# A change to a kernel

A Trainium2 kernel in raw Bass. Each change is traced through the code before it is run; then its result is given, and at the end why.

## The inputs

From the reference program:

~~~python
D_MODEL = 1024
BATCH = 1
SEQ = 256
DEPTH = 2
N_MEM = 256
HEAD_DIM = 64
MIX_WIDTH = 3 * D_MODEL // 4
MIX_HEADS = MIX_WIDTH // HEAD_DIM
MEM_HEADS = 4
MEM_WIDTH = MEM_HEADS * HEAD_DIM
NSA_KV_GROUPS = 4
NSA_GROUP_SIZE = MIX_HEADS // NSA_KV_GROUPS
KV_WIDTH = NSA_KV_GROUPS * HEAD_DIM
CMP_BLOCK = 32
CMP_STRIDE = 16
CMP_HIDDEN = 2 * HEAD_DIM
SEL_BLOCK = 64
SEL_TOPN = 16
WINDOW = 512
NSA_Q_BLOCK = 64
FORCE_SCORE = 1.0e4
NSA_IN = MIX_WIDTH + 6 * KV_WIDTH + 3 * MIX_HEADS + MEM_WIDTH
DECAY_LORA = 64
ICLR_LORA = 64
GATE_LORA = 160
RW_SHIFT = 3 * MIX_WIDTH + DECAY_LORA + ICLR_LORA + GATE_LORA
RW_IN = RW_SHIFT + MEM_WIDTH
GN_EPS = 64e-5
FFN_HIDDEN = -(-8 * D_MODEL // (3 * 256)) * 256
N_NSA = (DEPTH + 1) // 2
N_RWKV = DEPTH // 2
RMS_EPS = 1e-6
NEG_INF = -1e30
DEPTH_2 = 1
CHUNK = 128
N_SGU_GROUPS = 8
SGU_WIDTH = D_MODEL
SGU_GROUP_DIM = SGU_WIDTH // N_SGU_GROUPS
N_HEADS = 8
HEAD_DIM_2 = 128
ATTN_WIDTH = N_HEADS * HEAD_DIM_2
Q_BLOCK = 128
def setup_inputs(seed=0):
    out = dict(first_inputs(seed))
    for name, value in second_inputs(seed + 1).items():
        if name != "x":
            out[name + "_2"] = value
    return out
def setup_inputs(seed=0):
    import zlib
    import numpy as np
    out = dict(_drawn_inputs(seed))
    spreads = {}
    factors = {'norm_mem': 7.099,
     'rw_w2': 50.981,
     'rw_k_k': 24.576,
     'rw_lnx_b': 14.573,
     'nsa_gate_b': 3.416,
     'rw_a2': 3.084,
     'rw_k_a': 6.412,
     'rw_lnx_w': 7.101}
    for name, (base, spread) in spreads.items():
        noise = np.random.default_rng([zlib.crc32(name.encode()), seed]).standard_normal(out[name].shape)
        drawn = base * np.exp(spread * noise) if base else spread * noise
        out[name] = __import__('jax').numpy.asarray(drawn.astype(out[name].dtype))
    for name, factor in factors.items():
        out[name] = (out[name] * factor).astype(out[name].dtype)
    return out
~~~

## The kernel

This version passes the check below. Parts that the changes do not touch are left out, as marked.

~~~python
import math
from contextlib import ExitStack
import numpy as np
import concourse.bass as bass
from concourse import mybir
F32 = mybir.dt.float32
F32R = mybir.dt.float32r
ALU = mybir.AluOpType
ACT = mybir.ActivationFunctionType
AX = mybir.AxisListType
P = 128
D = 1024
S = 256
QT = S // P
# ... lines 15 to 18 left out
R = H // G
MH = 4
# ... lines 21 to 24 left out
CH = 64
NT = H * DH // P
EPS = 1e-6
GN_EPS = 64e-5
MERGES = (2, 4, 8, 16, 32)
# ... lines 30 to 45 left out
SLOPES = alibi_slopes(H)
# ... lines 47 to 49 left out
def shape_constants():
    i = np.arange(P)[:, None]
    t = np.arange(P)[None, :]
    parts = {}
# ... lines 54 to 65 left out
    for qt in range(QT):
# ... lines 67 to 75 left out
    for qt in range(QT):
# ... lines 77 to 86 left out
    at, cols = {}, 0
    for name, a in parts.items():
        at[name] = (cols, a.shape[1])
        cols += a.shape[1]
    return at, np.ascontiguousarray(np.concatenate([np.asarray(a, np.float32) for a in parts.values()], 1))
VEC = {}
# ... lines 93 to 95 left out
    VEC[_n] = (sum(k for _, k in VEC.values()), _k)
# ... lines 97 to 102 left out
def build(nc, T, out, ctx):
# ... lines 104 to 106 left out
    def sem(name):
        if name not in sems:
            sems[name] = ctx.enter_context(nc.semaphore(name))
        return sems[name]
# ... lines 111 to 113 left out
    def place(name, n, at=None, dtype=F32):
# ... lines 115 to 130 left out
    vec = place("vec", P)
# ... lines 132 to 138 left out
    zshift = place("zshift", 2 * 2 * (S + 1))
    zdelta = place("zdelta", 2 * S)
    small = place("small", 512)
# ... lines 142 to 157 left out
    fm = (tiles(act_hi), tiles(act_lo))
# ... lines 159 to 162 left out
    ident = C("ident")
    def V(name, i):
        if name == "block2":
            return gain2[:, i:i + 1]
        o, _ = VEC[name]
        return vec[:, o + i:o + i + 1]
# ... lines 169 to 174 left out
    small_at = [0]
# ... lines 176 to 205 left out
    cmp_w1 = memory[1].rearrange("p (v l e) -> p v l e", v=2, l=CMP_BLOCK // 2)
    gates = tiny(QT * 3 * H).rearrange("p (q c) -> p q c", q=QT)
    rsum = tiny(2 * 12).rearrange("p (u q) -> p u q", q=QT)
# ... lines 209 to 214 stand in the diff
    ssq = tiny(2 * 10).rearrange("p (r q) -> p r q", q=QT)
    rms = tiny(2 * 10).rearrange("p (r q) -> p r q", q=QT)
    c_cmp = tiny(24)
# ... lines 218 to 222 left out
    mem_fm = tuple(tiles(place(f"mem_{part}", KT * S, MEM + m * KT * S, F32R)) for m, part in enumerate(("hi", "lo")))
# ... lines 224 to 231 left out
    def sc(pr, us):
        if isinstance(us, int):
            us = slice(us, us + 1)
        part, first = (sc_parts[pr][0], 0) if us.start < 8 else (sc_parts[pr][1], 8)
# ... lines 236 to 243 left out
    kk, r_fm = ar[:, 0], ar[:, 1]
    b_fm = iclr = heads_fm()
    k_fm = kraw = heads_fm()
    v_fm = heads_fm()
    g_fm = heads_fm()
    bonus = heads_fm()
    AFTER = arena_at[0]
    sg, csum, e_in = heads_fm(), heads_fm(), heads_fm()
    lora = take(3 * S).rearrange("p (i t) -> p i t", i=3)
    cross = take(QT * 256).rearrange("p (q c) -> p q c", q=QT)
    knorm = take(S)
    assert arena_at[0] <= ARENA - 4 * H * DH
    e_neg = rows_tm[:, 0:NT * S].rearrange("p (i t) -> p i t", i=NT)
# ... lines 257 to 263 left out
    p_end = tiny(NT * 4).rearrange("p (i c) -> p i c", i=NT)
# ... lines 265 to 298 left out
    bank = [ctx.enter_context(nc.psum_tensor(f"bank{i}", [P, 512], F32)) for i in range(8)]
    number, uses, slots = {}, {}, []
    turn_of, fills, lower = [0, 0], [0] * 8, [3]
    def unit(name, banks=1, slot=None, upper=False, at=None):
        number[name] = len(number)
        uses[name] = []
        for n in range(banks):
            if at is not None:
                uses[name].append((at + n, fills[at + n]))
                fills[at + n] += 1
                continue
            b = 4 + turn_of[1] % 4 if upper else turn_of[0] % lower[0]
            turn_of[upper] += 1
            uses[name].append((b, fills[b]))
            fills[b] += 1
        if slot:
            slots.append((name, slot))
# ... lines 316 to 371 left out
    for j in Z_ORDER:
        if j == "qm1":
            unit("qm1", 1, slot_cols(rw, 2592, 2848))
        else:
            unit(f"z{j}", 1, slot_cols(rw, j * 256, j * 256 + (256 if j < 10 else P)))
        if j == 9:
            unit("scale_z", upper=True)
        if j == 3:
            for i in range(3):
                unit(f"w2_{i}"), unit(f"a2_{i}")
        if j == 5:
            for i in range(3):
# ... lines 384 to 393 stand in the diff
    def merge_units(kind, pr, s):
        for gi in range(3):
            if kind == "e":
                unit(f"e{pr}_{s}_{gi}", at=4 + turn_e[0] % 2)
                turn_e[0] += 1
            else:
                unit(f"{kind}{pr}_{s}_{gi}", at=turn_t[0] % 2)
# ... lines 401 to 405 left out
    def z_units(c):
        unit(f"z{c}c", 2, at=6)
    def u_units(c):
        unit(f"u{c}c_0", at=6), unit(f"u{c}c_1", at=7)
    def late_units(c):
        if c < 3:
            unit(f"h{c}c", at=2)
        unit(f"o{c}c", at=3)
    CHAIN_SLOTS = {("e", 2): ("u", 0), ("t", 2): ("late", 0), ("e", 4): ("z", 1), ("t", 4): ("u", 1), ("e", 8): ("late", 1),
                   ("t", 8): ("z", 2)}
# ... lines 416 to 427 stand in the diff
            for kind in ("e", "t"):
                merge_units(kind, pr, s)
                if pr and (kind, s) in CHAIN_SLOTS:
# ... lines 431 to 434 left out
    def out_row(j):
        unit(f"wo1_{j}", 4 if j == 3 else 0, slot_rows(T["w_o"][1], j), at=4)
# ... lines 437 to 494 left out
    unit_done = sem("unit_done")
    slot_landed = [sem(f"slot_landed{r}") for r in range(RING)]
    bank_free = [sem(f"bank_free{b}") for b in range(8)]
    def bank_of(name, i=0):
        return bank[uses[name][i][0]]
    def filled(name):
        return unit_done, number[name] + 1
    def evacuated(name, i=0):
        b, before = uses[name][i]
        return bank_free[b], before + 1
    def counter(name):
        return {"step": name, "counts": {}, "last": None}
    def tick(own, name=None):
        name = name or own["step"]
        own["counts"][name] = own["counts"].get(name, 0) + 1
        own["last"] = (sem(name), own["counts"][name])
        return sem(name)
    def freed(own, name, i=0):
        b, before = uses[name][i]
        own["last"] = (bank_free[b], before + 1)
        return bank_free[b]
    def last(own):
        return own["last"]
# ... lines 518 to 520 left out
    STAGES = {"mem1": range(0, 4), "fox": range(4, 12)}
# ... lines 522 to 555 left out
        src = T[name]
# ... lines 557 to 566 left out
    def _(sp):
        sp.dma_start(x_tm, T["x"][0].rearrange("(q p) c -> p q c", p=P)).then_inc(sem("x_in"), 16)
        sp.wait_ge(sem("vec_zero"), 1)
        for dst, src in vec_loads[1::2]:
            sp.dma_start(dst, src).then_inc(sem("vec_in"), 16)
        for n, (name, loads) in enumerate(slots):
            if n >= RING:
                sp.wait_ge(sem("lo_ready"), PIECES * (n - RING + 1))
            if name == "f0_in4":
                sp.wait_ge(*filled("f0_in0"))
# ... lines 577 to 580 left out
            if name == "f1_in4":
                sp.wait_ge(unit_done, number["f1_in0"] + 1)
# ... lines 583 to 595 left out
        for i in range(4):
            sp.wait_ge(sem("post_added"), 5 + i)
            qt, half = divmod(i, 2)
            c = slice(half * 512, (half + 1) * 512)
# ... lines 600 to 602 left out
    def _(pool):
        own = counter("pool_step")
        pool.memset(bn[:, 0:1], 1.0).then_inc(tick(own), 1)
# ... lines 606 to 614 stand in the diff
                for gi in range(3):
                    if li:
                        pool.wait_ge(*filled(f"e{pr}_{MERGES[li - 1]}_{gi}"))
                    elif pr:
                        pool.wait_ge(*filled(f"e0_32_{gi}"))
                    pool.tensor_tensor(
                        cms[gi], sc(pr, slice(gi * 4, gi * 4 + 4))[:, :, 0, :],
                        C(f"merge{s}").unsqueeze(1).to_broadcast((P, 4, CH)), ALU.mult).then_inc(tick(own, "merge_part"), 1)
    @block.tensor
    def _(pe):
        def begin(name):
            for b, before in uses.get(name, ()):
                if before:
                    pe.wait_ge(bank_free[b], before)
# ... lines 629 to 637 left out
        def fm_unit(name, act, half=None):
            if half != 1:
                begin(name)
            n = width[name] // KT
            w = split(name, KT)
            for c in range(0, n, P):
                if half is not None and half != c // P:
                    continue
                for k in range(KT):
                    if c == 0:
                        tile_ready(k)
                        if k % (KT // PIECES) == 0:
                            piece(name, k // (KT // PIECES))
                    ins = product(bank_of(name)[0:min(n, P), c * 2:c * 2 + S], [a[:, k, c:min(c + P, n)] for a in w],
                                  [a[:, k, :] for a in act], k == 0, k == KT - 1)
            if half != 0:
                ins.then_inc(unit_done, 1)
# ... lines 655 to 707 left out
        def to_fm(ready, value, step=0):
# ... lines 709 to 766 left out
        def values(n):
            _, _, v, w, _ = head_parts(n)
            pe.wait_ge(sem("pt_copied"), n + 1)
            if n >= 1:
                pe.wait_ge(sem("o_read"), n)
# ... lines 772 to 780 left out
        def attention(which, between=None):
            nonlocal stage
            stage = STAGES[which]
            lag = 1
            for n in range(stage[0], stage[-1] + lag + 2):
                if n in stage:
                    scores(n)
                if between:
                    between(n - stage[0])
                if n - lag in stage:
                    turn(n - lag)
                if n - lag - 1 in stage:
                    values(n - lag - 1)
# ... lines 794 to 800 left out
        def cross_product(step):
            qt, a, half = step // 4, step // 2 % 2, step % 2
            if step == 0:
                pe.wait_ge(*evacuated("crT"))
# ... lines 805 to 809 left out
            ins = product(bank_of("wo1_3", 2 * qt + half)[:, :], [v[:, k, qt * P:(qt + 1) * P] for v in fm],
                          [v[:, a, half * 512:(half + 1) * 512] for v in split("wo1_3", 2)], a == 0, False)
            if step == 7:
# ... lines 813 to 821 stand in the diff
                        for a in range(3):
                            ins = pe.transpose(bank_of(name)[:, a * P:(a + 1) * P], src[:, 3 * h + a, tok], ident)
                        ins.then_inc(unit_done, 1)
            def chunk_scores(pr):
                for j in range(3):
                    begin(f"sc{pr}_{j}_0"), begin(f"sc{pr}_{j}_1")
                    for a in range(2):
                        i = 2 * j + a
                        for q in range(2):
                            tok = slice((2 * pr + q) * CH, (2 * pr + q + 1) * CH)
                            for m, src in enumerate((b_fm, k_fm)):
                                for p in range(2):
                                    o = bank_of(f"sc{pr}_{j}_{p}")[half[q], (2 * a + m) * P:(2 * a + m + 1) * P]
                                    ins = pe.matmul(o.rearrange("p (b t) -> p b t", b=2), src[half[p], i, tok],
                                                    ar[half[p], :, i, tok], start=True, stop=True)
                                    if (a, q, m) == (1, 1, 1):
                                        ins.then_inc(unit_done, 1)
            def first_sums(pr):
                for p in range(2):
                    begin(f"y0{pr}_{p}")
                    pe.wait_ge(*evacuated(f"sc{pr}_2_{p}"))
                    pe.wait_ge(*evacuated(f"tr{pr}_2_1"))
# ... lines 844 to 847 left out
                    ins.then_inc(unit_done, 1)
                for gi in range(3):
# ... lines 850 to 856 left out
                    ins.then_inc(unit_done, 1)
            def merge_left(pr, li):
                s = MERGES[li]
                for gi in range(3):
                    name = f"e{pr}_{s}_{gi}"
                    begin(name)
                    pe.wait_ge(sem("merge_part"), 15 * pr + 3 * li + gi + 1)
# ... lines 864 to 898 left out
            def chunk_rows(c):
# ... lines 900 to 914 left out
                for w in range(2):
                    pe.wait_ge(*evacuated(f"tr{pr}_{w}_0")), pe.wait_ge(*evacuated(f"tr{pr}_{w}_1"))
# ... lines 917 to 935 left out
            def chunk_out(c):
# ... lines 937 to 945 left out
                if c < 3:
                    ins.then_inc(unit_done, 1)
# ... lines 948 to 952 left out
                        ins = pe.matmul(bank_of(f"o{c}c")[half[p], i * DH:(i + 1) * DH], u_tm[rq, u * DH:(u + 1) * DH],
                                        sc(pr, u)[rq, 0, 1, :], start=False, stop=(i == NT - 1))
# ... lines 955 to 963 stand in the diff
                    for kind, merge in (("e", merge_left), ("t", merge_right)):
                        merge(pr, li)
# ... lines 966 to 975 left out
        pe.transpose(bank[0][:, 0:P], vec_rows, ident).then_inc(sem("table_full"), 1)
        to_fm("tm_ready", 1)
        fm_ready()
        def duplicate(v):
# ... lines 980 to 989 left out
            ins.then_inc(unit_done, 1)
        def hidden_layer(v):
# ... lines 992 to 999 left out
            ins.then_inc(unit_done, 1)
# ... lines 1001 to 1129 left out
        def head_sums(name, src, ready, step):
            begin(name)
            for i in range(NT):
                pe.wait_ge(sem(ready), 1 + step * (i // 2))
                ins = pe.matmul(bank_of(name)[0:H, 0:S], C("head_sel")[:, i * H:(i + 1) * H], src[:, i, :],
                                start=(i == 0), stop=(i == NT - 1))
            ins.then_inc(unit_done, 1)
        def head_spread(tag, src):
            for j in range(3):
# ... lines 1139 to 1143 left out
                ins.then_inc(unit_done, 1)
        def decay_and_rate():
            pe.wait_ge(sem("lora_in"), 80)
            pe.wait_ge(sem("lora_ready"), 3)
            for j in range(3):
                for n, r in (("w2", slice(0, DH)), ("a2", slice(DH, P))):
# ... lines 1150 to 1154 left out
                    ins.then_inc(unit_done, 1)
        def out_gate():
            for j in range(3):
# ... lines 1158 to 1163 left out
                ins.then_inc(unit_done, 1)
        def bonus_sums():
            pe.wait_ge(sem("sumsrc_ready2"), 1)
            for j in range(3):
                begin(f"bs_{j}")
# ... lines 1169 to 1178 stand in the diff
                bonus_sums()
        fm_unit("z9", fm)
        spread_scale("z")
        fm_unit("z10", fm)
        fm_unit("qm1", fm)
        fm_unit("z3", fm)
        decay_and_rate()
        fm_unit("z4", fm)
        fm_unit("z5", fm)
# ... lines 1188 to 1200 stand in the diff
            begin(f"gm_{j}")
            pe.matmul(bank_of(f"gm_{j}")[:, :], C("head_ones"),
                      y_fm[:, 2 * j:2 * j + 2, :].rearrange("p a t -> p (a t)"), start=True, stop=True).then_inc(unit_done, 1)
        for step in (4, 5, 6):
            cross_product(step)
# ... lines 1206 to 1219 left out
        for j in range(2):
# ... lines 1221 to 1224 left out
            ins.then_inc(unit_done, 1)
# ... lines 1226 to 1238 left out
        pe.matmul(o[0:NFH, P:S], logf[:, 1, :], C("tri"), start=False, stop=True).then_inc(unit_done, 1)
# ... lines 1240 to 1274 left out
    def _(act):
        own = counter("act_step")
        tiles2 = lambda a: a.rearrange("p i t -> p (i t)")
        copy = ACT.Identity
# ... lines 1279 to 1281 left out
        for dst, src in vec_loads[0::2]:
# ... lines 1283 to 1304 left out
        for dst, src in smalls:
# ... lines 1306 to 1323 left out
        def ahead(name):
            split_to(split_end(name))
# ... lines 1326 to 1345 left out
        def evac(name, dst, func=copy, scale=1.0, src=None):
            act.wait_ge(*filled(name))
            act.activation(dst, bank_of(name)[:, :] if src is None else src, func, scale=scale).then_inc(freed(own, name), 1)
        def two(name):
            return bank_of(name)[:, :].rearrange("p (q c) -> p q c", q=2)
# ... lines 1351 to 1367 left out
        def attention(which, between=None, to_end=False):
            st = STAGES[which]
            for n in range(st[0], st[-1] + (3 if to_end else 2)):
                if n in st:
                    exps(n)
                if to_end:
                    between(n - st[0])
                if n - 1 in st:
                    copy_pt(n - 1)
                if between and not to_end and n in st:
                    between(n - st[0])
# ... lines 1379 to 1413 left out
        def pair_exps(s):
# ... lines 1415 to 1418 left out
            for p in range(2):
                src = bank[4 + p] if kind == "mem0" else sbuf_s[:, p * 512:(p + 1) * 512]
                for qt, c, nk in pair_segments(s):
                    o = p * 512 + c
                    ins = act.activation(sbuf_p[:, o:o + nk], src[:, c:c + nk], ACT.Exp, bias=pair_max[:, s, p, qt:qt + 1],
                                         scale=1.0 if kind == "mem0" else SLOPES[head_of(p, i)],
# ... lines 1425 to 1433 left out
        def queries(j):
            act.wait_ge(*filled(f"q{j}"))
            for a in range(2):
                i = 2 * j + a
                ins = act.activation(qT[:, i, :], bank_of(f"q{j}")[:, a * S:(a + 1) * S], copy,
                                     scale=C("q_scale")[:, i:i + 1])
# ... lines 1440 to 1501 left out
        squares(3, x_tm)
        from_banks([(fm, lambda k: ("norm1", 8 + k))], 0)
# ... lines 1504 to 1513 stand in the diff
        act.wait_ge(sem("zmix_ready"), 2)
        act.activation(lora[0:DH, 0, :], lora[0:DH, 0, :], ACT.Tanh).then_inc(tick(own, "lora_ready"), 1)
# ... lines 1516 to 1518 left out
        for j in range(3):
            for n, dst, b0 in (("w2", sg, "rw_w0"), ("a2", iclr, "rw_a0")):
                act.wait_ge(*filled(f"{n}_{j}"))
                act.activation(dst[:, 2 * j, :], bank_of(f"{n}_{j}")[:, 0:S], ACT.Sigmoid, bias=V(b0, 2 * j))
                act.activation(dst[:, 2 * j + 1, :], bank_of(f"{n}_{j}")[:, S:2 * S], ACT.Sigmoid,
                                        bias=V(b0, 2 * j + 1)).then_inc(freed(own, f"{n}_{j}"), 1)
        ahead("z4")
        act.wait_ge(sem("csum_ready"), 1)
        act.activation(flat(e_in), flat(csum), ACT.Exp, scale=-C0).then_inc(tick(own, "exps_ready"), 1)
        act.activation(flat(e_neg), flat(csum), ACT.Exp, scale=C0).then_inc(tick(own, "exps_ready"), 1)
        ahead("z5")
        for j in range(3):
            evac(f"g2_{j}", g_fm[:, 2 * j:2 * j + 2, :].rearrange("p a t -> p (a t)"))
        act.wait_ge(sem("kk_ready"), 1)
        act.activation(flat(kk_sq), flat(kk), ACT.Square).then_inc(tick(own, "sumsrc_ready"), 1)
# ... lines 1534 to 1541 stand in the diff
                for p in range(2):
                    evac(f"u{c}c_{p}", u_tm[rq, p * 384:(p + 1) * 384], src=bank_of(f"u{c}c_{p}")[rq, 0:384])
            if hop == "late":
# ... lines 1545 to 1550 stand in the diff
            for p in range(2):
                evac(f"y0{pr}_{p}", y0[pr][:, p * 384:(p + 1) * 384], src=bank_of(f"y0{pr}_{p}")[:, 0:384])
            for gi in range(3):
                evac(f"ti{pr}_1_{gi}", flat(tms[gi]), src=bank_of(f"ti{pr}_1_{gi}")[:, 0:4 * CH])
            for s in MERGES:
                for gi in range(3):
                    evac(f"e{pr}_{s}_{gi}", flat(ems[gi]), src=bank_of(f"e{pr}_{s}_{gi}")[:, 0:4 * CH])
# ... lines 1558 to 1560 left out
                if pr:
                    li = MERGES.index(s)
                    for i in range(li, NT if s == 32 else li + 1):
                        act.wait_ge(sem("bonus_ready"), i + 1)
                        act.activation(g_fm[:, i, :], g_fm[:, i, :], copy, scale=V("rw_lnx_w", i)).then_inc(tick(own, "gate_scaled"), 1)
# ... lines 1566 to 1581 left out
        for j in range(3):
            act.wait_ge(sem("mix1_ready"), j + 1)
            act.activation(fm[0][:, 2 * j:2 * j + 2, :], mix_fm[:, 2 * j:2 * j + 2, :], copy).then_inc(tick(own, "mix1_hi"), 1)
# ... lines 1585 to 1605 left out
        part = lambda dst, j: dst[:, :, j * 256:(j + 1) * 256]
# ... lines 1607 to 1629 left out
        st = STAGES["fox"]
# ... lines 1631 to 1651 left out
    def _(dve):
        own = counter("dve_step")
        flat = lambda a: a.rearrange("p i t -> p (i t)")
# ... lines 1655 to 1720 left out
        def ahead(name):
            split_to(split_end(name))
# ... lines 1723 to 1752 left out
        def evac(name, dst, src=None):
            dve.wait_ge(*filled(name))
            dve.tensor_copy(dst, bank_of(name)[:, :] if src is None else src).then_inc(freed(own, name), 1)
        def two(name):
            return bank_of(name)[:, :].rearrange("p (q c) -> p q c", q=2)
        def product_tile(final, i):
            if i == 0:
                dve.wait_ge(sem("tile0_done"), ROW_PRODUCTS.index(final) + 1)
            if i == 2:
                dve.wait_ge(*filled(final))
        def residual(tag, final):
            for i in range(4):
                product_tile(final, i)
                o = x_tm[:, i // 2, (i % 2) * 512:(i % 2 + 1) * 512]
                dve.tensor_tensor(o, bank_of(tag, i)[:, :], o, ALU.add).then_inc(freed(own, tag, i), 1)
            dve.wait_ge(*last(own))
        def maxima(n):
# ... lines 1770 to 1778 left out
            for qt, c, nk in head_parts(n)[4]:
                o = (n % 2) * 512 + c
                dve.tensor_tensor_reduce(
                    out=sbuf_s[:, o:o + nk], in0=score_bank(n)[:, c:c + nk], in1=C("causal")[:, c:c + nk], scale=1.0,
                    scalar=-3e38, op0=ALU.add, op1=ALU.max, accum_out=nmax[:, n, qt:qt + 1]).then_inc(tick(own), 1)
            dve.wait_ge(*last(own))
            dve.tensor_scalar(nmax[:, n, :], nmax[:, n, :], -1.0, None, ALU.mult).then_inc(tick(own, "nmax_ready"), 1)
        def finish(n):
# ... lines 1787 to 1790 left out
            w = P if kind == "fox" else DH
            for qt in range(QT):
                o = qt * P
# ... lines 1794 to 1800 stand in the diff
                if n in st:
                    maxima(n)
                if between and (to_end or n in st):
# ... lines 1804 to 1809 stand in the diff
            dve.tensor_tensor(hT[1][:, j, :], hidden[:, j % 2, :], hT[0][:, j, :].bitcast(F32),
                              ALU.subtract).then_inc(tick(own, "hidden_lo"), 1)
        def ffn(tag, base):
            for j in range(FT):
                if j == 0:
                    scale_rows_ready(tag)
                dve.wait_ge(*filled(f"{tag}_in{j}"))
                dve.tensor_tensor(scaled[:, j % 2, :].rearrange("p (b t) -> p b t", b=2), two(f"{tag}_in{j}"), scaled_pair(),
                                  ALU.mult).then_inc(freed(own, f"{tag}_in{j}"), 1)
# ... lines 1819 to 1831 left out
        dve.tensor_copy(vec[:, :], bank[0][:, 0:P]).then_inc(tick(own, "tables"), 1)
# ... lines 1833 to 1836 left out
        def lay_blocks(v):
            for gp in range(2):
                dve.wait_ge(*filled(f"dup{v}"))
# ... lines 1840 to 1848 left out
                ins.then_inc(freed(own, f"dup{v}", gp), 1)
# ... lines 1850 to 1928 left out
        def compressed_finish():
            part = zshift[:, 0:2 * 384].rearrange("p (b g r d) -> p b g r d", b=2, g=2, r=R)
# ... lines 1931 to 2004 left out
        zs = zshift[:, :].rearrange("p (b a t) -> p b a t", b=2, a=2)
        dve.memset(zs[:, :, :, 0:1], 0.0).then_inc(tick(own), 1)
        dve.wait_ge(*last(own))
        zd = zdelta[:, :].rearrange("p (a t) -> p a t", a=2)
        dsts = [r_fm[:, i, :] for i in range(NT)] + [kraw[:, i, :] for i in range(NT)] + \
               [v_fm[:, i, :] for i in range(NT)] + [lora[:, i, :] for i in range(3)]
        mixed = [0]
        def mix(name):
            j, m = int(name[1:]), mixed[0]
            mixed[0] += 1
            if name == "z9":
                scale_rows_ready("z")
            dve.wait_ge(*filled(name))
            z = zs[:, m % 2]
            rows = slice(0, P) if j < 10 else slice(0, 32)
            n = 2 if j < 10 else 1
# ... lines 2021 to 2026 stand in the diff
            for a in range(n):
                i = 2 * j + a
                mu = V("rw_mu", i) if j < 10 else vec[0:32, MU_LAST:MU_LAST + 1]
                ins = dve.scalar_tensor_tensor(out=dsts[i][rows], in0=zd[rows, a, :], scalar=mu,
# ... lines 2031 to 2076 stand in the diff
        dve.scalar_tensor_tensor(out=qmem[:, :].rearrange("p (b t) -> p b t", b=2), in0=two("qm1"), scalar=DH ** -0.5, in1=scaled_pair(),
                                 op0=ALU.mult, op1=ALU.mult).then_inc(freed(own, "qm1"), 1)
        ahead("qm1")
        mix("z3")
        mix("z4")
        for j in range(3):
            dve.wait_ge(*evacuated(f"w2_{j}"))
            for i in (2 * j, 2 * j + 1):
                ins = dve.tensor_tensor_scan(csum[:, i, :], C("chunk_keep"), sg[:, i, :], 0.0, ALU.mult, ALU.add)
        ins.then_inc(tick(own, "csum_ready"), 1)
        mix("z5")
        for i in range(NT):
# ... lines 2089 to 2098 stand in the diff
            if hop == "z":
                dve.wait_ge(*filled(f"z{c}c"))
                for p in range(2):
                    y = y0[c // 2][rq, p * 384:(p + 1) * 384]
                    dve.wait_ge(*evacuated(f"y0{c // 2}_{p}"))
                    dve.tensor_tensor(y, bank_of(f"z{c}c", p)[rq, 0:384], y, ALU.add).then_inc(freed(own, f"z{c}c", p), 1)
            if hop == "late" and c < 3:
                dve.wait_ge(*filled(f"h{c}c"))
# ... lines 2107 to 2109 left out
                if c:
                    dve.tensor_tensor(new, h, state[:, c % 2], ALU.add).then_inc(freed(own, f"h{c}c"), 1)
                    dve.wait_ge(*last(own))
                    dve.tensor_tensor(new, new, decay, ALU.mult).then_inc(tick(own, "state_ready"), 1)
                else:
                    dve.tensor_tensor(new, h, decay, ALU.mult).then_inc(freed(own, f"h{c}c"), 1)
                dve.wait_ge(*last(own))
        for pr in PR:
            for j, p in SCORE_BLOCKS:
                dve.wait_ge(*filled(f"sc{pr}_{j}_{p}"))
                u = p * NT + 2 * j
                dve.tensor_tensor(sc(pr, slice(u, u + 2)).rearrange("p u (c b) t -> p (u c) (b t)", c=2),
                                  bank_of(f"sc{pr}_{j}_{p}")[:, :].rearrange("p (c t) -> p c t", c=4),
                                  wmask, ALU.mult).then_inc(freed(own, f"sc{pr}_{j}_{p}"), 1)
            dve.wait_ge(*last(own))
            for gi in range(3):
                us = slice(4 * gi, 4 * gi + 4)
                dve.tensor_tensor(tt[pr][:, us, :], sc(pr, us)[:, :, 0, :],
                                  C("merge1").unsqueeze(1).to_broadcast((P, 4, CH)), ALU.mult).then_inc(tick(own), 1)
# ... lines 2129 to 2134 stand in the diff
                    dve_hop(*CHAIN_SLOTS["e", s])
                for gi in range(3):
                    name = f"t{pr}_{s}_{gi}"
                    dve.wait_ge(*filled(name))
                    us = slice(4 * gi, 4 * gi + 4)
                    v4 = bank_of(name)[:, :].rearrange("p (b u t) -> p b u t", b=2, u=4)
                    if s < 32:
                        dve.tensor_tensor(tms[gi], v4[:, 1], tms[gi], ALU.add).then_inc(tick(own), 1)
                    dve.tensor_tensor(tt[pr][:, us, :], v4[:, 0], tt[pr][:, us, :], ALU.add).then_inc(freed(own, name), 1)
# ... lines 2144 to 2150 stand in the diff
                if pr and ("t", s) in CHAIN_SLOTS:
                    dve_hop(*CHAIN_SLOTS["t", s])
                if pr and s == 16:
# ... lines 2154 to 2156 left out
        for j in range(3):
            dve.wait_ge(*filled(f"gm_{j}"))
            t = slice(2 * j, 2 * j + 2)
            dve.scalar_tensor_tensor(out=flat(y_fm[:, t, :]), in0=bank_of(f"gm_{j}")[:, :],
                                              scalar=-1.0 / DH, in1=flat(y_fm[:, t, :]), op0=ALU.mult, op1=ALU.add).then_inc(freed(own, f"gm_{j}"), 1)
        split_to(split_no["wo1_0"] + 1)
        dve.wait_ge(*filled("gv"))
        dve.tensor_scalar(narrow[0:H, :], bank_of("gv")[0:H, 0:S], 1.0 / DH, GN_EPS,
                          ALU.mult, ALU.add).then_inc(freed(own, "gv"), 1)
        dve.wait_ge(*last(own))
        def weigh(j):
# ... lines 2168 to 2170 left out
            dve.tensor_tensor(flat(y_fm[:, t, :]), flat(y_fm[:, t, :]), flat(g_fm[:, t, :]), ALU.mult).then_inc(tick(own), 1)
        def low_mix(j):
            dve.wait_ge(sem("mix1_hi"), j + 1)
            ts = slice(2 * j, 2 * j + 2)
            dve.tensor_tensor(fm[1][:, ts, :], mix_fm[:, ts, :], fm[0][:, ts, :].bitcast(F32),
                              ALU.subtract).then_inc(tick(own, "mix1_lo"), 1)
# ... lines 2177 to 2181 left out
        for j in range(3):
            dve.wait_ge(*filled(f"gr_{j}"))
            ts = slice(2 * j, 2 * j + 2)
            dve.tensor_tensor(flat(y_fm[:, ts, :]), bank_of(f"gr_{j}")[:, :], flat(y_fm[:, ts, :]), ALU.mult).then_inc(freed(own, f"gr_{j}"), 1)
            dve.wait_ge(*last(own))
            dve.tensor_tensor(mix_fm[:, ts, :], y_fm[:, ts, :], bonus[:, ts, :], ALU.add).then_inc(tick(own, "mix1_ready"), 1)
# ... lines 2188 to 2204 left out
        for qt in range(QT):
# ... lines 2206 to 2294 left out
        def part(a, j):
# ... lines 2296 to 2306 left out
        st = STAGES["fox"]
# ... lines 2308 to 2356 left out
~~~

## The check

Each version is built for the chip and then run in the instruction-level simulator with its race detector on. The run must end, and the outputs must be finite and agree with the reference within bounds. A version can fail by a data race, a semaphore race, a deadlock, NaN or inf, wrong values, a read of memory that it has not written, or a refusal by the build. The simulator fills memory that was never written with NaN and refuses most reads of bytes that still belong to an earlier tile. The race detector takes semaphore waits and drains, with what follows from them, as order. Queue order serves between TensorE's matmuls and transposes, except in the row-tile case below; on another engine it does not order a compute instruction's write after an earlier compute instruction's read, whatever the distance. It also counts as data races, when nothing orders them, two engines on one PSUM bank and 32-partition quadrant, reads included; two matmuls from different row tiles of one tiling mode into one bank and quadrant; and two Pool instructions in which different Q7 cores both read or both write the same 16 partitions, the cores being counted from each operand's start partition. A wait on an engine's compute instruction covers its earlier compute instructions. Most reads of SBUF or PSUM bytes last written under another tensor's name are refused, padding included.

## Change 1, to the kernel above

~~~diff
--- before.py
+++ after.py
@@ -209,6 +209,8 @@
     nmax = tiny(2 * 12).rearrange("p (u q) -> p u q", q=QT)
     coef = tiny(2 * 12).rearrange("p (u q) -> p u q", q=QT)
     PAIRS = [("sel", i) for i in range(NT)] + [("win", i) for i in range(NT)] + [("mem0", i) for i in range(2)]
+    mu_rest = small[:, small_at[0]:small_at[0] + 20]
+    rate_rest = small[:, small_at[0] + 20:small_at[0] + 20 + NT]
     pair_sum = tiny(4 * len(PAIRS)).rearrange("p (s h q) -> p s h q", h=2, q=QT)
     pair_max = tiny(4 * len(PAIRS)).rearrange("p (s h q) -> p s h q", h=2, q=QT)
     pair_coef = tiny(4 * len(PAIRS)).rearrange("p (s h q) -> p s h q", h=2, q=QT)
@@ -384,10 +386,10 @@
                 unit(f"g2_{i}")
         if j == 0:
             unit("kn")
-        if j in (1, 7):
+        if j in (2, 7):
             for i in range(3):
-                unit(f"kb_{i}" if j == 1 else f"bs_{i}")
-    unit("crT")
+                unit(f"kb_{i}" if j == 2 else f"bs_{i}")
+    EARLY_Z, LATE_Z = 5, ["z0", "z1", "z2", "z6", "z7", "z8"]
     PR = range(2)
     SCORE_BLOCKS = [(j, p) for j in range(3) for p in range(2)]
     turn_t, turn_e = [0], [0]
@@ -416,12 +418,19 @@
     LAST_HOPS = [("u", 2), ("late", 2), ("z", 3), ("u", 3), ("late", 3)]
     CROSS_AFTER = {("late", 2): 1, ("z", 3): 2, ("late", 3): 3}
     HOP_UNITS = {"z": z_units, "u": u_units, "late": late_units}
-    for pr in PR:
-        for w in range(3):
+    def row_units(pr, parts):
+        for w in parts:
             for h in range(2):
                 unit(f"tr{pr}_{w}_{h}", 1, upper=True)
+    def score_units(pr):
         for j, p in SCORE_BLOCKS:
             unit(f"sc{pr}_{j}_{p}", 1)
+    row_units(0, (0, 1))
+    score_units(0)
+    unit("crT")
+    row_units(0, (2,))
+    row_units(1, range(3))
+    score_units(1)
     for pr in PR:
         first_units(pr)
         for s in MERGES:
@@ -606,9 +615,6 @@
         pool.memset(vec_rows, 0.0).then_inc(tick(own, "vec_zero"), 1)
         pool.wait_ge(sem("csum_ready"), 1)
         pool.tensor_tensor(sg, csum, sg, ALU.subtract).then_inc(tick(own, "cexc_ready"), 1)
-        pool.wait_ge(sem("bk_ready"), 1)
-        pool.tensor_tensor(b_fm, b_fm, e_neg, ALU.mult)
-        pool.tensor_tensor(k_fm, k_fm, e_neg, ALU.mult).then_inc(tick(own, "bk_scaled"), 1)
         for pr in PR:
             pool.wait_ge(*evacuated(f"sc{pr}_2_1"))
             for li, s in enumerate(MERGES):
@@ -813,9 +819,20 @@
                 ins.then_inc(unit_done, 1)
         def wkv():
             half = [slice(q * CH, (q + 1) * CH) for q in range(2)]
-            def token_rows(pr):
+            def cross_turn():
+                begin("crT")
+                pe.wait_ge(sem("o_read"), MH)
+                for a in range(2):
+                    for qt in range(QT):
+                        ins = pe.transpose(bank_of("crT")[:, a * S + qt * P:a * S + (qt + 1) * P],
+                                           cross[:, qt, a * P:(a + 1) * P], ident)
+                ins.then_inc(unit_done, 1)
+            def token_rows(pr, parts):
                 tok = slice(pr * P, (pr + 1) * P)
-                for w, src in enumerate((b_fm, k_fm, v_fm)):
+                for w in parts:
+                    src = (b_fm, k_fm, v_fm)[w]
+                    if w == 2:
+                        pe.wait_ge(sem("zmix_ready"), 11)
                     for h in range(2):
                         name = f"tr{pr}_{w}_{h}"
                         begin(name)
@@ -955,9 +972,12 @@
                 ins.then_inc(unit_done, 1)
             hops = {"z": state_sums, "u": chunk_rows, "late": chunk_out}
             pe.wait_ge(sem("wkv_ready"), 1)
-            for pr in PR:
-                token_rows(pr)
-                chunk_scores(pr)
+            token_rows(0, (0, 1))
+            chunk_scores(0)
+            cross_turn()
+            token_rows(0, (2,))
+            token_rows(1, range(3))
+            chunk_scores(1)
             for pr in PR:
                 first_sums(pr)
                 for li, s in enumerate(MERGES):
@@ -1169,10 +1189,10 @@
                 pe.matmul(bank_of(f"bs_{j}")[:, :], C("head_ones"),
                           bonus[:, 2 * j:2 * j + 2, :].rearrange("p a t -> p (a t)"), start=True, stop=True).then_inc(unit_done, 1)
         def z_with_memory(step):
-            fm_unit(("z0", "z1", "z2", "z6", "z7", "z8")[step], fm)
+            fm_unit(LATE_Z[step], fm)
             if step == 0:
                 head_sums("kn", kk_sq, "sumsrc_ready", 0)
-            if step == 1:
+            if step == 2:
                 pe.wait_ge(sem("knorm_ready"), 1)
                 head_spread("kb", knorm)
             if step == 4:
@@ -1188,13 +1208,6 @@
         out_gate()
         pe.wait_ge(*evacuated("qm1"))
         attention("mem1", z_with_memory)
-        begin("crT")
-        pe.wait_ge(sem("o_read"), MH)
-        for a in range(2):
-            for qt in range(QT):
-                ins = pe.transpose(bank_of("crT")[:, a * S + qt * P:a * S + (qt + 1) * P],
-                                   cross[:, qt, a * P:(a + 1) * P], ident)
-        ins.then_inc(unit_done, 1)
         wkv()
         pe.wait_ge(*evacuated("o3c"))
         for j in range(3):
@@ -1504,10 +1517,29 @@
         ahead("f0_out10")
         root(3)
         flat = lambda a: a.rearrange("p i t -> p (i t)")
+        zs = zshift[:, :].rearrange("p (b a t) -> p b a t", b=2, a=2)
+        zd = zdelta[:, :].rearrange("p (a t) -> p a t", a=2)
+        def z_kept(step):
+            name = LATE_Z[step]
+            act.wait_ge(*evacuated(name))
+            act.wait_ge(sem("zmix_ready"), EARLY_Z + step)
+            for a in range(2):
+                i = 2 * int(name[1:]) + a
+                ins = act.activation(zd[:, a, :], zs[:, (EARLY_Z + step) % 2, a, 1:S + 1], copy, scale=mu_rest[:, i:i + 1])
+            ins.then_inc(tick(own, "z_kept"), 1)
         def z_with_memory(step):
-            ahead(("z0", "z1", "z2", "z6", "z7", "z8")[step])
+            ahead(LATE_Z[step])
+            if step == 0:
+                act.wait_ge(sem("rest_ready"), 2)
+            z_kept(step)
             if step == 0:
                 evac("kn", knorm[0:H, :], ACT.Sqrt, src=bank_of("kn")[0:H, 0:S])
+                for i in range(NT):
+                    ins = act.activation(csum[:, i, :], iclr[:, i, :], ACT.Identity, bias=rate_rest[:, i:i + 1], scale=V("rw_k_a", i))
+                ins.then_inc(tick(own, "rate_ready"), 1)
+            if step == 5:
+                for j in range(3):
+                    evac(f"bs_{j}", flat(bonus[:, 2 * j:2 * j + 2, :]))
         ahead("z9")
         ahead("z10")
         ahead("qm1")
@@ -1534,8 +1566,6 @@
         act.wait_ge(sem("cexc_ready"), 1)
         act.activation(flat(sg), flat(sg), ACT.Exp, scale=-C0).then_inc(tick(own, "exps_ready"), 1)
         attention("mem1", z_with_memory, True)
-        act.wait_ge(*filled("crT"))
-        act.activation(fm[0][:, 6:8, :], two("crT"), copy).then_inc(tick(own, "cross_hi"), 1)
         def act_hop(hop, c):
             rq = slice((c % 2) * CH, (c % 2 + 1) * CH)
             if hop == "u":
@@ -1545,6 +1575,9 @@
                 evac(f"o{c}c", y_fm[:, :, c * CH:(c + 1) * CH], src=bank_of(f"o{c}c")[:, 0:384].rearrange("p (i t) -> p i t", i=NT))
         for pr in PR:
             for w in range(3):
+                if pr == 0 and w == 2:
+                    act.wait_ge(*filled("crT"))
+                    act.activation(fm[0][:, 6:8, :], two("crT"), copy).then_inc(tick(own, "cross_hi"), 1)
                 for h in range(2):
                     evac(f"tr{pr}_{w}_{h}", kbv_tm[pr][:, w, h * 384:(h + 1) * 384], src=bank_of(f"tr{pr}_{w}_{h}")[:, 0:384])
         for pr in PR:
@@ -1794,7 +1827,7 @@
                 dst = {"mem1": cross, "fox": tm}[kind][:, qt, i * w:(i + 1) * w]
                 ins = dve.tensor_scalar(dst, o_bank(n)[:, o:o + w], coef[:, n, qt:qt + 1], None, ALU.mult)
             ins.then_inc(tick(own, "o_read"), 1)
-        def attention(which, between=None, to_end=False):
+        def attention(which, between=None, to_end=False, after=None):
             st = STAGES[which]
             lag = 1
             for n in range(st[0], st[-1] + lag + 2):
@@ -1804,6 +1837,8 @@
                     between(n - st[0])
                 if n - lag - 1 in st:
                     finish(n - lag - 1)
+                if after:
+                    after(n - st[0])
             dve.wait_ge(*last(own))
         def low_hidden(j, base):
             dve.wait_ge(sem("hidden_hi"), base + j + 1)
@@ -2021,6 +2056,14 @@
             dve.tensor_tensor(z[rows, 0:n, 1:S + 1], two(name)[rows, 0:n, :], scaled_pair()[rows, 0:n, :],
                               ALU.mult).then_inc(freed(own, name), 1)
             ahead(name)
+            if name in LATE_Z:
+                dve.wait_ge(sem("z_kept"), LATE_Z.index(name) + 1)
+                for a in range(2):
+                    ins = dve.scalar_tensor_tensor(out=dsts[2 * j + a], in0=z[:, a, 0:S], scalar=V("rw_mu", 2 * j + a),
+                                                   in1=zd[:, a, :], op0=ALU.mult, op1=ALU.add)
+                ins.then_inc(tick(own, "zmix_ready"), 1)
+                dve.wait_ge(*last(own))
+                return
             dve.wait_ge(*last(own))
             dve.tensor_tensor(zd[rows, 0:n, :], z[rows, 0:n, 0:S], z[rows, 0:n, 1:S + 1], ALU.subtract).then_inc(tick(own), 1)
             dve.wait_ge(*last(own))
@@ -2031,46 +2074,42 @@
                                                in1=z[rows, a, 1:S + 1], op0=ALU.mult, op1=ALU.add)
             ins.then_inc(tick(own, "zmix_ready"), 1)
             dve.wait_ge(*last(own))
-        def z_with_memory(step):
-            mix(("z0", "z1", "z2", "z6", "z7", "z8")[step])
+        def late_mix(step):
+            mix(LATE_Z[step])
+        def prepare(step):
             if step == 0:
-                dve.wait_ge(sem("exps_ready"), 3)
-                for i in range(NT):
-                    dve.tensor_scalar(csum[:, i, :], iclr[:, i, :], 1.0, V("rw_k_a", i), ALU.subtract, ALU.mult).then_inc(tick(own), 1)
-                dve.wait_ge(*last(own))
-                dve.scalar_tensor_tensor(out=flat(kraw), in0=flat(csum), scalar=1.0, in1=flat(kraw),
-                                         op0=ALU.add, op1=ALU.mult).then_inc(tick(own), 1)
                 dve.wait_ge(*evacuated("kn"))
                 dve.tensor_scalar(knorm[0:H, :], knorm[0:H, :], 1e-12, None, ALU.max).then_inc(tick(own), 1)
                 dve.wait_ge(*last(own))
                 dve.reciprocal(knorm[0:H, :], knorm[0:H, :]).then_inc(tick(own, "knorm_ready"), 1)
             if step == 1:
+                dve.wait_ge(sem("rate_ready"), 1)
+                dve.tensor_tensor(flat(kraw), flat(csum), flat(kraw), ALU.mult).then_inc(tick(own), 1)
+                dve.wait_ge(*last(own))
+            if step == 2:
                 for j in range(3):
                     dve.wait_ge(*filled(f"kb_{j}"))
                     part = flat(kk[:, 2 * j:2 * j + 2, :])
                     dve.scalar_tensor_tensor(out=part, in0=part, scalar=-1.0, in1=bank_of(f"kb_{j}")[:, :],
                                              op0=ALU.mult, op1=ALU.mult).then_inc(freed(own, f"kb_{j}"), 1)
-                dve.wait_ge(*last(own))
-            if step == 2:
                 for i in range(NT):
                     ins = dve.scalar_tensor_tensor(out=bonus[:, i, :], in0=r_fm[:, i, :], scalar=V("rw_r_k", i),
                                                    in1=kraw[:, i, :], op0=ALU.mult, op1=ALU.mult)
                 ins.then_inc(tick(own, "sumsrc_ready2"), 1)
                 dve.wait_ge(*last(own))
+            if step == 3:
                 dve.scalar_tensor_tensor(out=flat(b_fm), in0=flat(kk), scalar=-1.0, in1=flat(iclr),
-                                         op0=ALU.mult, op1=ALU.mult).then_inc(tick(own, "bk_ready"), 1)
+                                         op0=ALU.mult, op1=ALU.mult).then_inc(tick(own), 1)
                 dve.wait_ge(*last(own))
-            if step == 3:
+                dve.wait_ge(sem("exps_ready"), 3)
                 dve.tensor_tensor(flat(kk), flat(kk), flat(sg), ALU.mult).then_inc(tick(own), 1)
+                dve.tensor_tensor(flat(b_fm), flat(b_fm), flat(e_neg), ALU.mult).then_inc(tick(own), 1)
             if step == 4:
-                dve.tensor_tensor(flat(r_fm), flat(r_fm), flat(e_in), ALU.mult).then_inc(tick(own, "wkv_ready"), 1)
-                dve.tensor_copy(p_end, e_in.rearrange("p i (c t) -> p i c t", t=CH)[:, :, :, CH - 1]).then_inc(tick(own), 1)
-                dve.wait_ge(sem("bk_scaled"), 1)
-            if step == 5:
-                for j in range(3):
-                    dve.wait_ge(*filled(f"bs_{j}"))
-                    t = slice(2 * j, 2 * j + 2)
-                    dve.tensor_tensor(bonus[:, t, :], two(f"bs_{j}"), v_fm[:, t, :], ALU.mult).then_inc(freed(own, f"bs_{j}"), 1)
+                dve.tensor_tensor(flat(k_fm), flat(k_fm), flat(e_neg), ALU.mult).then_inc(tick(own), 1)
+                dve.tensor_tensor(flat(r_fm), flat(r_fm), flat(e_in), ALU.mult).then_inc(tick(own), 1)
+                dve.tensor_copy(p_end, e_in.rearrange("p i (c t) -> p i c t", t=CH)[:, :, :, CH - 1]).then_inc(tick(own, "wkv_ready"), 1)
+        for part, (o, n) in ((mu_rest, VEC["rw_mu"]), (rate_rest, VEC["rw_k_a"])):
+            dve.tensor_scalar(part, vec[:, o:o + n], -1.0, 1.0, ALU.mult, ALU.add).then_inc(tick(own, "rest_ready"), 1)
         mix("z9")
         mix("z10")
         dve.wait_ge(*filled("qm1"))
@@ -2089,10 +2128,7 @@
             ins = dve.tensor_scalar(kk[:, i, :], kraw[:, i, :], V("rw_k_k", i), None, ALU.mult)
         ins.then_inc(tick(own, "kk_ready"), 1)
         dve.wait_ge(*last(own))
-        attention("mem1", z_with_memory, True)
-        dve.wait_ge(sem("cross_hi"), 1)
-        dve.tensor_tensor(fm[1][:, 6:8, :], two("crT"), fm[0][:, 6:8, :].bitcast(F32),
-                          ALU.subtract).then_inc(freed(own, "crT"), 1)
+        attention("mem1", late_mix, True, prepare)
         wmask = C("wkv_mask").unsqueeze(1).to_broadcast((P, 4, 2 * CH))
         def dve_hop(hop, c):
             rq = slice((c % 2) * CH, (c % 2 + 1) * CH)
@@ -2129,6 +2165,10 @@
                 dve.wait_ge(*last(own))
                 dve.tensor_tensor(tt[pr][:, us, :], tt[pr][:, us, :],
                                   C("chunk_ident").unsqueeze(1).to_broadcast((P, 4, CH)), ALU.add).then_inc(tick(own, "tt_init"), 1)
+            if pr == 0:
+                dve.wait_ge(sem("cross_hi"), 1)
+                dve.tensor_tensor(fm[1][:, 6:8, :], two("crT"), fm[0][:, 6:8, :].bitcast(F32),
+                                  ALU.subtract).then_inc(freed(own, "crT"), 1)
         for pr in PR:
             for s in MERGES:
                 if pr and ("e", s) in CHAIN_SLOTS:
@@ -2144,7 +2184,12 @@
                 dve.wait_ge(*last(own))
                 if pr == 0:
                     li = MERGES.index(s)
-                    for i in range(li, NT if s == 32 else li + 1):
+                    tiles_now = range(li, NT if s == 32 else li + 1)
+                    for i in tiles_now:
+                        dve.wait_ge(*evacuated(f"bs_{i // 2}"))
+                        dve.tensor_tensor(bonus[:, i, :], bonus[:, i, :], v_fm[:, i, :], ALU.mult).then_inc(tick(own), 1)
+                    dve.wait_ge(*last(own))
+                    for i in tiles_now:
                         dve.scalar_tensor_tensor(out=bonus[:, i, :], in0=bonus[:, i, :], scalar=V("rw_lnx_b", i), in1=g_fm[:, i, :],
                                                  op0=ALU.add, op1=ALU.mult).then_inc(tick(own, "bonus_ready"), 1)
                     dve.wait_ge(*last(own))
~~~

### Trace

1. Hunks in order.
 - `mu_rest`/`rate_rest` take 26 columns of `small` at `small_at[0]`, the bytes `pair_sum` then takes.
 - The `kb` units move from after z1 to after z2. `crT` moves behind the scores of pair 0, and rows and scores are split into `row_units`/`score_units`.
 - Pool loses the two `e_neg` products and `bk_ready`/`bk_scaled`.
 - PE: `crT` becomes `cross_turn()` inside `wkv`, `token_rows` takes parts, and part 2 waits `zmix_ready` 11.
 - ACT: `z_kept` writes `zd`, `rate_ready` writes `csum`, the `bs` banks go to `bonus`, and `cross_hi` moves.
 - DVE: `after` hook, short mix for late tiles, `prepare`, `rest_ready`, moved `crT` low part, product by `v_fm` in the merges.

2. Does the alias of `pair_sum` hurt? `pair_sum` has 4*14 = 56 columns, so 20+6 fit inside. The pair list names sel, win and mem0, and the attention here is mem1, which uses `nmax`, `coef` and their kin. The tensor name is still `small`. ACT waits `rest_ready` 2 before its first read of either part, which orders the new values.

3. Late mix arithmetic. The old result was (prev - z)*mu + z; the new one is prev*mu + (1-mu)*z. Early mixes are z9, z10, z3, z4, z5 (m = 0..4), so step 0 has m = 5 and half 1, matching `(EARLY_Z + step) % 2`. Step 3 (z6) has m = 8, half 0, and reads mu columns 12 and 13. Step 5 (z8) has m = 10 and columns 16, 17 of 20. ACT waits `evacuated(name)`, so z is written, and `zmix_ready` 5+step, so the earlier reads of `zd` are over. DVE waits `z_kept` step+1 before reading `zd`. Total `zmix_ready` is 5+6 = 11, the number that part 2 waits for.

4. `csum` is now written by ACT after ACT's own reads of it. Queue order does not order that. The write follows `evac("kn", ...)`, which waits `filled("kn")`. PE's `head_sums("kn", kk_sq, "sumsrc_ready", 0)` waits for the Square, an ACT instruction later than both exponentials of `csum`. The wait covers those reads and the Sigmoid writes of `iclr`. Pool's read is covered by `act.wait_ge(sem("cexc_ready"), 1)`. The value iclr*ka + (1-ka) equals the old factor, and DVE multiplies it after `rate_ready`.

5. `iclr` and `b_fm` share bytes. DVE overwrites them at step 3, past `rate_ready` at step 1, so ACT's read is over. `exps_ready` 3 precedes the uses of `sg` and `e_neg`. The step 4 products touch `k_fm`, `r_fm` and `p_end`; `wkv_ready` on the last one covers the earlier ones, those of step 3 included.

6. Can the steps deadlock? PE step 2 waits `knorm_ready`, given by DVE in `prepare(0)`. PE step 4 waits `sumsrc_ready2`, given in `prepare(2)`. `finish(0)` in DVE step 2 needs `values(0)` of PE step 2, which comes behind the kb spread. ACT frees `bs_*` at step 5 after `z_kept(5)`, which needs z8 filled. With rotation over three banks z8 would reuse the bank of `bs_0` and this would stall. The old DVE code also ran z8's mix before freeing `bs_0`, and it passes, and both layouts have bs_0, bs_1, bs_2, z8 in a row. Hence the rotation there spans banks 0 to 3, and z8 takes z7's bank.

7. `bonus`: ACT writes slice j after `filled(f"bs_{j}")`, so the matmul has read it. In the merges DVE waits `evacuated(f"bs_{i // 2}")`, multiplies by `v_fm`, waits, then adds the bias. For s = 32 the tiles are 4 and 5, so all six are covered.

8. Unit numbers follow PE's issue order: tr0 parts 0 and 1, sc0, crT, tr0 part 2, tr1, sc1. ACT evacuates in the tr/crT order; DVE takes sc0, then the low half of crT, then sc1. Each producer is ahead of its consumer.

9. What did the removed crT block carry? It held `pe.wait_ge(sem("o_read"), MH)` before `wkv()`. MH is 4, so PE knew that `finish(3)` had read its output bank. Now `wkv` waits `wkv_ready` 1, then issues `token_rows(0, (0, 1))` and `chunk_scores(0)`; the `o_read` wait comes only in `cross_turn()`.

10. Is `finish(3)` covered by `wkv_ready`? DVE's loop has n-st[0] = 0..5 and runs `finish(n - lag - 1)`. At step 4 it runs finish(2), then `prepare(4)` with the `wkv_ready` increment. Step 5 runs mix z8, then finish(3), then `prepare(5)`, which does nothing. So finish(3) comes after the increment. On PE, values(3) waits `o_read` 3, covering finish(2) only.

11. Which banks do the rows take? `row_units(0, (0, 1))` makes 2*2 = 4 units with `upper=True`, b = 4 + turn % 4, so they fill banks 4, 5, 6 and 7 once each, whatever the starting turn. The definition of `o_bank` is left out. Banks 0 to 3 rotate among z, kb and bs units through all six steps (step 6), while attention accesses are signalled by `o_read` and `pt_copied` rather than `bank_free`. The output bank read in finish(3) therefore lies in 4 to 7.

12. Could `begin` close it? It waits `bank_free[b]` for earlier units of that bank. `finish` ends in `.then_inc(tick(own, "o_read"), 1)`, not `freed`, so its read is not counted there. Besides `begin`, the printed row code ahead of `pe.transpose` has only the part 2 wait, and `zmix_ready` 11 also precedes finish(3).

13. The transposes of tr0_0 and tr0_1 come right behind values(3) in PE's queue. One of them writes the bank whose 128 partitions DVE's `tensor_scalar(dst, o_bank(n)...)` reads for stage 3, with nothing ordering the two. By the Trainium skill's PSUM page, TensorE writing and VectorE reading one bank and quadrant together is a collision whose reads return wrong data.

14. Weighing: mix, rate, bonus and alias are closed by printed waits. The lost `o_read` guard is not, and it is missing on every schedule. The forecast is a data race in PSUM between the first row transposes of `wkv` and the last mem1 output read; wrong cross values would only follow from it. The remaining doubt is the unseen `o_bank`.

Verdict before the run: it fails with a data race (chance of passing: 12 in 100).

### Result

The version failed with a data race.

~~~text
PsumBankConflict: PSUM bank conflict (core 0): DVE READ(bank7) and the earlier PE WRITE(bank7) both use PSUM bank 7, partitions 0-31, and nothing orders them: the earlier instruction is PE instruction #3187 and engine DVE is only synchronized with PE instructions through #3181.
Prior Instruction I-4174 :  PE Matmult out=[dt.float32@bank7_set+256:[[512, 128], [1, 128]]] in=[dt.float32@cst_54_set:[[2534, 128], [1, 128]], dt.float32@arena_68_set+12544:[[28672, 128], [1, 128]]] start_tensor_calc=True stop_tensor_calc=True is_transpose=True tile_size=(128, 128) tile_position=(0, 0)  update:S[unit_done]++1
Current Instruction I-13235 : DVE TensorScalarPtr wait:S[dve_step]>=110 out=[dt.float32@arena_68_set+24512:[[28672, 128], [1, 64]]] in=[dt.float32@bank7_set:[[512, 128], [1, 64]], dt.float32@small_65_set+126:[[512, 128], [1, 1]]] op0=AluOpType.mult reverse0=False op1=AluOpType.bypass reverse1=False apply_transpose=False is_tensor_scalar_addr=False is_scalar_tensor_tensor=False is_tensor_tensor_scan=False negate_second_output=False 
~~~

## Trying a fix

Steps 9 to 13 found this. The PE WRITE(bank7), instruction #3187, is a transpose of the first rows in `wkv`; the DVE READ(bank7) is the `tensor_scalar` of `finish(3)`. `wkv_ready` precedes that read, and the `o_read` wait for `MH` stands too late, in `cross_turn`. It has to precede `token_rows(0, (0, 1))`.

~~~diff
--- before.py
+++ after.py
@@ -822,5 +822,4 @@
             def cross_turn():
                 begin("crT")
-                pe.wait_ge(sem("o_read"), MH)
                 for a in range(2):
                     for qt in range(QT):
@@ -973,4 +972,5 @@
             hops = {"z": state_sums, "u": chunk_rows, "late": chunk_out}
             pe.wait_ge(sem("wkv_ready"), 1)
+            pe.wait_ge(sem("o_read"), MH)
             token_rows(0, (0, 1))
             chunk_scores(0)
~~~

The moved wait orders all rows, scores and `crT` after `finish(3)`. It cannot deadlock by the printed code: z8 and `values(3)` are already issued when PE waits, and DVE's last mix needs only `z_kept` 6 from ACT. The count stays `MH`. What remains is a second fault later on, such as bytes shared with `v_fm`, now read in the merges, or the new order of `crT` among the score banks; the left-out placements leave that open. Chance of passing: 80 in 100.

The patched version passed the check.

The run confirms that the moved wait closes the fault; the patched version was not run on a chip. It cures the fault and keeps the new place of `crT`. It gives up the overlap of the early rows and `chunk_scores(0)` with `finish(3)`, although the message shows only bank 7 in conflict. A wait ahead of the row unit in that bank would be narrower. The bytes shared with `v_fm` that the forecast fears rest on left-out lines; this run shows no fault there.

## Why change 1 failed

The deciding rule is that TensorE and VectorE may not use one PSUM bank and quadrant without order. It stands in the check's own terms and in the PSUM page of the Trainium skill. Before the change, the `o_read` wait of the `crT` block stood ahead of all of `wkv()` and protected these rows. On a chip the attention output may come out wrong, through a collision there or because the transposes overwrite it before it is read; neither was run.

The trace in hindsight. The forecast before the run was right. Steps 9 to 13 decided it, and they hold. Step 11 inferred the output bank, since `o_bank` is left out; the message settles it as bank 7 for this read. Step 6 inferred a four-bank rotation from the passing order, because the lines that change `lower` are left out; the patched version, with the same unit sequence there, ends without the stall.

To carry over. When a block that begins with a semaphore wait is moved later on an engine, check every instruction now issued ahead of it that touches the bytes, or the PSUM bank and quadrant, that the wait protected, and whether another wait covers the last use signalled by that semaphore.
